# A change to a kernel

A Trainium2 kernel in Tile. Each change is traced through the code before it is run; then its result is given, and at the end why.

## The inputs

From the reference program:

~~~python
D_MODEL = 1024
BATCH = 1
SEQ = 512
DEPTH = 2
GRID_W = 64
CTX_LEN = 256
HEAD_DIM = 64
A_HEADS = 8
A_KV_HEADS = 2
A_WINDOW = 128
A_BLOCK = 128
B_HEADS = 8
NA_ROWS = 8
NA_COLS = 16
QA_W = A_HEADS * HEAD_DIM
KVA_W = A_KV_HEADS * HEAD_DIM
QKVB_W = B_HEADS * HEAD_DIM
EVEN_SPLITS = (QA_W, QA_W + KVA_W, QA_W + 2 * KVA_W, QA_W + 2 * KVA_W + QKVB_W, QA_W + 2 * KVA_W + 2 * QKVB_W)
EVEN_IN = QA_W + 2 * KVA_W + 3 * QKVB_W
EVEN_OUT = (A_HEADS + B_HEADS) * HEAD_DIM
C_HEADS = 16
C_Q_RANK = 384
C_KV_RANK = 256
C_NOPE = 64
C_ROPE = 32
C_V = 64
C_IN = C_Q_RANK + C_KV_RANK + C_ROPE
C_OUT = C_HEADS * C_V
Q_BLOCK = 128
D_FF = 4 * D_MODEL
N_EVEN = (DEPTH + 1) // 2
N_ODD = DEPTH // 2
ROPE_THETA = 10000.0
NORM_EPS = 1e-6
NEG_INF = -1e30
kernel_name = 'hybrid_prefix_dit_block'
~~~

The reference program's inputs, by name, type and shape:

~~~text
x: float32 [1, 512, 1024]
c: float32 [1, 1024]
ctx: float32 [1, 256, 1024]
c_ctx: float32 [1024]
ada_w: float32 [2, 1024, 6144]
ada_b: float32 [2, 6144]
norm_mix: float32 [2, 1024]
norm_mlp: float32 [2, 1024]
mlp_w1: float32 [2, 1024, 4096]
mlp_w2: float32 [2, 4096, 1024]
e_w_in: float32 [1, 1024, 2304]
e_w_out: float32 [1, 1024, 1024]
a_q_norm: float32 [1, 64]
a_k_norm: float32 [1, 64]
a_sink: float32 [1, 8]
b_q_norm: float32 [1, 64]
b_k_norm: float32 [1, 64]
b_rpb: float32 [1, 8, 15, 31]
o_w_in: float32 [1, 1024, 672]
o_qa_norm: float32 [1, 384]
o_kva_norm: float32 [1, 256]
o_w_uq: float32 [1, 384, 1536]
o_w_ukv: float32 [1, 256, 2048]
o_qn_nope: float32 [1, 64]
o_qn_rope: float32 [1, 32]
o_kn_nope: float32 [1, 64]
o_kn_rope: float32 [1, 32]
o_w_out: float32 [1, 1024, 1024]
~~~

## The kernel

This version passes the check below. Parts that the changes do not touch are left out, as marked.

~~~python
from collections import defaultdict
from contextlib import ExitStack
import numpy as np
import concourse.bass as bass
import concourse.tile as tile
from concourse import mybir
from concourse._compat import with_exitstack
F32 = mybir.dt.float32
F32R = mybir.dt.float32r
BF16 = mybir.dt.bfloat16
AF = mybir.ActivationFunctionType
ALU = mybir.AluOpType
AX = mybir.AxisListType
NL = 512
NCX = 256
NT = NL + NCX
EPS = 1e-6
RPB_PAD = 24
SEG = ((0, NL), (NL, NCX))
WCOLS = 1024
UNITS0_OF = {"kva": 0, "qa01": 1, "qa23": 2, "kqb0": 3, "kqb1": 4, "kqb2": 5, "kqb3": 6}
class Clock:
    LAG = {("pe", "act"): 0.2, ("pe", "dve"): 0.2, ("act", "pe"): 0.25, ("dve", "pe"): 0.25, ("pool", "pe"): 0.2,
           ("pool", "dve"): 0.08, ("dma", "pe"): 0.0, (None, "pe"): 0.0}
    def __init__(self):
        self.t = defaultdict(float)
        self._done = defaultdict(lambda: (0.0, None))
        self._used = defaultdict(lambda: (0.0, None))
# ... lines 29 to 37 left out
    def at(self, a, table, eng):
# ... lines 39 to 92 left out
class Engine:
    def __init__(self, eng, name, clock):
        self.eng, self.name, self.clock = eng, name, clock
# ... lines 96 to 102 left out
class Ring:
    def __init__(self, clock, pool, tags, shape, dtype=F32):
        self.clock, self.pool, self.shape, self.dtype = clock, pool, shape, dtype
        self.free = [(0.0, t) for t in tags]
        self.held, self.gone = {}, []
# ... lines 108 to 111 left out
    def get(self, name, shape=None, dtype=None):
        slot = min(self.free, key=lambda f: f[0])
        self.free.remove(slot)
        shape = list(shape or self.shape)
        if isinstance(slot[1], str):
            t = self.pool.tile(shape, dtype or self.dtype, tag=slot[1], bufs=1, name=name)
        else:
            t = slot[1][:, 0:int(np.prod(shape[1:]))]
            if len(shape) == 3:
                t = t.rearrange("p (a b) -> p a b", a=shape[1])
        self.clock.set_done(t, slot[0], None)
        self.clock.set_used(t, slot[0], None)
        self.held[t.tensor.name, t.offset] = slot[1]
        return t
    def put(self, t):
        slot = self.held.pop((t.tensor.name, t.offset))
        if not any(slot is g for g in self.gone):
            self.free.append((self.clock.used(t), slot))
    def drop(self, views):
        self.gone += views
        self.free = [f for f in self.free if not any(f[1] is g for g in views)]
    def give(self, other):
        slot = min(self.free, key=lambda f: f[0])
        self.free.remove(slot)
        other.free.append(slot)
class Need:
    def __init__(self, ring, n):
        self.ring, self.n = ring, n
    def ready(self):
        f = self.ring.free
        return sorted(x[0] for x in f)[self.n - 1] if len(f) >= self.n else None
class Slots:
    def __init__(self, tiles):
        self.free = list(tiles)
        self.gone = []
    def drop(self, t):
        self.gone.append(t)
        self.free = [f for f in self.free if f is not t]
    def ready(self):
        return 0.0 if self.free else None
    def get(self):
        return self.free.pop(0)
    def put(self, t):
        if not any(t is g for g in self.gone):
            self.free.append(t)
def begins(clock, wants):
    est = clock.t["pe"] + 0.03
    for d in wants:
# ... lines 160 to 162 left out
        elif hasattr(d, "ready"):
            r = d.ready()
            if r is None:
# ... lines 166 to 170 left out
def weave(clock, streams, always):
# ... lines 172 to 177 left out
    for g in streams:
        w = advance(g)
        if w is not None:
            live.append([g, w])
    while live:
        best = None
        for e in live:
            est = begins(clock, e[1])
            if est is not None and (best is None or est < best[0] - 1e-9):
                best = (est, e)
        assert best is not None, "no stream can go on"
# ... lines 189 to 191 left out
        if w is None:
# ... lines 193 to 195 left out
def chain(*gens):
    for g in gens:
        yield from g
@with_exitstack
def hybrid_block(
    ctx: ExitStack,
    tc: tile.TileContext,
    xT: bass.AP,
# ... lines 204 to 209 stand in the diff
    mlp_w2: bass.AP,
    e_w_in: bass.AP,
    e_w_out: bass.AP,
    gains: bass.AP,
    rows: bass.AP,
    rpb: bass.AP,
    e_w_v: bass.AP,
    o_w_in: bass.AP,
    o_w_qkv: bass.AP,
    o_w_out: bass.AP,
    ident_in: bass.AP,
    perm_in: bass.AP,
    rope_in: bass.AP,
    ropeq_in: bass.AP,
    rope96_in: bass.AP,
    wmask_in: bass.AP,
    nmask_in: bass.AP,
    out: bass.AP,
):
    nc = tc.nc
    ctx.enter_context(tc.manual_schedule())
# ... lines 231 to 233 left out
    sp = Engine(nc.sync, "sp", ck)
    mm = pe.matmul
    nc.scalar.preload_act_table_set("natural_log_exp_and_others")
    cp = ctx.enter_context(tc.tile_pool(name="cp", bufs=1))
    big = ctx.enter_context(tc.tile_pool(name="big", bufs=1))
    wp = ctx.enter_context(tc.tile_pool(name="wp", bufs=1))
    sm = ctx.enter_context(tc.tile_pool(name="sm", bufs=4))
    pp = ctx.enter_context(tc.tile_pool(name="pp", bufs=1, space=bass.MemoryType.PSUM))
    def area(tag):
        return big if tag in ("A", "B", "x") else late
# ... lines 244 to 247 left out
    def lazy(tag, n, shape):
        box = []
        def f():
            if not box:
                box.append(ring(late, tag, n, shape))
            return box[0]
        return f
    sqs, qgs = lazy("sq", 2, [128, NT]), lazy("qg", 5, [128, NT])
# ... lines 256 to 259 left out
    cc_sb = const(cc, "cc_sb", sp)
    x_sb = big.tile([128, 8, NT], F32, tag="x", name="x_in")
    xv, cv = xT.rearrange("(k p) t -> p k t", p=128), ctxT.rearrange("(k p) t -> p k t", p=128)
    for k in range(0, 8, 2):
        sp.dma_start(x_sb[:, k:k + 2, 0:NL], xv[:, k:k + 2])
        sp.dma_start(x_sb[:, k:k + 2, NL:NT], cv[:, k:k + 2])
    ident = const(ident_in, "ident")
    adab_sb = const(ada_b, "adab_sb")
    norms_sb = const(norms, "norms_sb")
    gains_sb = const(gains, "gains_sb")
    rows_sb = const(rows, "rows_sb")
# ... lines 271 to 282 left out
    def prepare_constants():
# ... lines 284 to 289 left out
        dve.tensor_scalar(nsink, sinks[:, :, None].to_broadcast([128, 8, 2]), -1.0, None, op0=ALU.mult)
        dve.tensor_copy(ident_b, ident)
    class Weights:
        def __init__(self, seq):
            self.seq, self.at = seq, 0
            self.raws = ring(wp, "raw", 3, [128, WCOLS])
            self.his = ring(wp, "wh", 3, [128, WCOLS], F32R)
            self.los = ring(wp, "wl", 3, [128, WCOLS], F32R)
            self.loaded, self.split = [], []
            self.spare, self.lent, self.lead = 0, 0, 1.5
        def load(self, most=9):
            while most > 0 and self.at < len(self.seq) and len(self.raws.free) > self.spare - self.lent:
                ap, name = self.seq[self.at]
                self.at += 1
                most -= 1
                n = ap.shape[1] * ap.shape[2] if len(ap.shape) == 3 else ap.shape[1]
                raw = self.raws.get(f"raw_{name}", [128, n])
                sp.dma_start(raw, ap.rearrange("p k m -> p (k m)") if len(ap.shape) == 3 else ap)
                self.loaded.append((raw, n, name))
        def pump(self, force=False, eng=None):
            while self.loaded and self.his.free and (
                    force or max(ck.done(self.loaded[0][0]), self.his.ready()) <= ck.t["pe"] + self.lead):
                raw, n, name = self.loaded.pop(0)
# ... lines 313 to 318 left out
                self.load()
        def take(self, name):
            if not self.split:
                self.load()
                self.pump(True)
            w = self.split.pop(0)
            assert w[2] == name, (w[2], name)
# ... lines 326 to 335 left out
    def copy(dst, src, psum=True):
        e = pick(src.free_size(), psum)
        if e is act:
            act.activation(dst, src, AF.Copy)
        else:
            dve.tensor_copy(dst, src)
# ... lines 342 to 345 left out
    def split(hi, lo, src, eng=None):
        copy(hi, src, False)
        (eng or pick2(src.free_size())).tensor_tensor(lo, src, hi.bitcast(F32), op=ALU.subtract)
    def hi_of(dst, src, g=None):
        e = pick(src.free_size(), True)
        if e is act:
            act.activation(dst, src, AF.Copy, scale=1.0 if g is None else g)
        elif g is None:
# ... lines 354 to 356 left out
    def lo_of(dst, src, hi, g=None):
        if g is None:
# ... lines 359 to 367 left out
        mm(ps, wh, ah, start=first, stop=False)
        mm(ps, wh, al, start=False, stop=False)
        mm(ps, wl, ah, start=False, stop=last)
# ... lines 371 to 373 left out
    def gemm(ps, w, a, kt=8):
# ... lines 375 to 379 left out
        mm(ps, ah, wh, start=first, stop=False)
        mm(ps, ah, wl, start=False, stop=False)
        mm(ps, al, wh, start=False, stop=last)
    UNITS0 = ["kva", "qa01", "vb0", "qa23", "kqb0", "kqb1", "vb1", "kqb2", "vb2", "kqb3", "vb3"]
    seq = []
    for i, u in enumerate(UNITS0):
        if u[0] == "v":
            seq.append((e_w_v[int(u[2])], u))
        else:
            seq += [(e_w_in[UNITS0_OF[u], j], f"{u}_{j}") for j in range(2)]
    seq += [(e_w_out[m], f"eo{m}") for m in range(8)]
    def mlp_seq(layer):
        for c in range(4):
            for f in range(8):
                yield mlp_w1[layer, c * 8 + f], f"w1_{layer}_{c}_{f}"
            for m in range(8):
                yield mlp_w2[layer, c, m], f"w2_{layer}_{c}_{m}"
    seq += list(mlp_seq(0))
    seq += [(o_w_in[t], f"oi{t}") for t in (3, 4, 0, 1, 2)]
    for i in range(4):
        seq += [(o_w_qkv[i, :, 0:896], f"kv{2 * i}")] + ([(o_w_in[5], "oi5")] if i == 0 else [])
        seq += [(o_w_qkv[i, :, 896:1664], f"uq{i}"), (o_w_qkv[i, :, 1664:2176], f"kv{2 * i + 1}")]
    seq += [(o_w_out[m], f"oo{m}") for m in range(8)]
# ... lines 403 to 472 stand in the diff
        for cond in range(2):
            dve.scalar_tensor_tensor(
                a[:, :, cond], sc[:, :, cond], 1.0, norms_sb[:, which, layer, :],
                op0=ALU.add, op1=ALU.mult)
        return a, mod[layer][:, 24 * which:24 * which + 8, :]
    def gate(layer, which):
        return mod[layer][:, 24 * which + 16:24 * which + 24, :]
    def rsq(parts, n, name, box):
        v = sm.tile([128, 32], F32, tag="v", name=f"v_{name}")
        for st, c0, inv in parts:
            dve.tensor_scalar(v[:, c0:c0 + st.free_size()], st, float(inv), EPS, op0=ALU.mult, op1=ALU.add)
# ... lines 484 to 488 left out
        w = sm.tile([128, 32], F32, tag="w", bufs=2, name=f"w_{name}")
        dve.tensor_tensor(w[:, 0:n], y0[:, 0:n], y0[:, 0:n], op=ALU.mult)
        dve.tensor_tensor(w[:, 0:n], w[:, 0:n], v[:, 0:n], op=ALU.mult)
        dve.tensor_scalar(w[:, 0:n], w[:, 0:n], -0.5, 1.5, op0=ALU.mult, op1=ALU.add)
# ... lines 493 to 502 left out
    def spread(r, y, t0, n, p=(0, 128)):
        for t in range(n // 128):
            c = t0 // 128 + t
            mm(r[p[0]:p[1], t * 128:(t + 1) * 128], y[:, c:c + 1].to_broadcast([128, p[1] - p[0]]), ident,
               start=True, stop=True, skip_group_check=True)
    class Fold:
        def __init__(self, mring, xt, T, cf, tags, name):
            self.x, self.T, self.cf, self.name, self.mring = xt, T, cf, name, mring
            self.hh = area(tags[0]).tile([128, 8, T + 2], F32R, tag=tags[0], name=f"hh_{name}")
            self.hl = area(tags[1]).tile([128, 8, T + 2], F32R, tag=tags[1], name=f"hl_{name}")
            b = cf[1]
            copy(self.hh[:, :, NL:NL + 2], b, False)
            dve.tensor_tensor(self.hl[:, :, NL:NL + 2], b, self.hh[:, :, NL:NL + 2].bitcast(F32), op=ALU.subtract)
            self.parts = [(0, 0, NL, 0)] + ([(1, NL, NCX, NL + 2)] if T == NT else [])
        def put(self, k):
            a = self.cf[0]
            for si, t0, n, c0 in self.parts:
                act.activation(self.hh[:, k, c0:c0 + n], self.x[:, k, t0:t0 + n], AF.Copy, scale=a[:, k, si:si + 1])
                dve.scalar_tensor_tensor(self.hl[:, k, c0:c0 + n], self.x[:, k, t0:t0 + n], a[:, k, si:si + 1],
                                         self.hh[:, k, c0:c0 + n].bitcast(F32), op0=ALU.mult, op1=ALU.subtract)
            sq = sqs().get(f"nsq_{self.name}{k}")
            act.activation(sq[:, 0:self.T], self.x[:, k, 0:self.T], AF.Square)
            if k == 0:
                self.acc = sq
            elif k < 7:
                pool.tensor_tensor(self.acc[:, 0:self.T], self.acc[:, 0:self.T], sq[:, 0:self.T], op=ALU.add)
                sqs().put(sq)
            else:
                dve.tensor_tensor(self.acc[:, 0:self.T], self.acc[:, 0:self.T], sq[:, 0:self.T], op=ALU.add)
                sqs().put(sq)
        def stat(self):
            nb = self.T // 128
            st = self.mring.get(f"nst_{self.name}", [128, 16])
# ... lines 536 to 539 left out
            self.mring.put(st)
            self.r = qgs().get(f"fr_{self.name}")
            return box[0]
        def spread(self, y):
            for si, t0, n, _ in self.parts:
                r = self.mring.get(f"nr_{self.name}{si}")
                spread(r, y, t0, n)
                copy(self.r[:, t0:t0 + n], r[:, 0:n])
                self.mring.put(r)
        def free(self):
            qgs().put(self.r)
        def segs(self):
            if self.T == NT:
                return [(NL, NCX + 2, [(1, NL, NCX, 2)], 0), (0, NL, [(0, 0, NL, 0)], None)]
            return [(256, 258, [(0, 256, 256, 0)], 256), (0, 256, [(0, 0, 256, 0)], None)]
        def evac(self, ps, seg, dst, box):
            _, _, parts, sh = seg
            if sh is not None:
# ... lines 558 to 562 left out
    class Half:
        def __init__(self, name, emit, locs, chunks, dst, ready, sdone=None, vdone=None, sink=None):
            self.name, self.emit, self.locs, self.chunks, self.dst, self.ready = name, emit, locs, chunks, dst, ready
            self.sdone, self.vdone, self.sink = sdone or (lambda: None), vdone or (lambda: None), sink
            self.vready = lambda: True
            self.scored = 0
            self.p = [None, None]
    class LazyV:
        def __init__(self, f):
            self.f = f
        def __getitem__(self, h):
            return self.f(h)
    def scores(halves, S, P, sums, h, turn):
        for i, hf in enumerate(halves):
# ... lines 577 to 607 left out
            for b in range(2):
                act.activation(p[:, b, 0:256], c[:, b, :], AF.Exp, bias=nm[:, b:b + 1],
                               accum_out=hf.sums[:, 0, h, b:b + 1])
            S.put(c)
            for s, b, w, _ in loc:
                act.activation(p[:, b, 256:256 + w], s, AF.Exp, bias=nm[:, b:b + 1],
                               accum_out=hf.sums[:, 1, h, b:b + 1])
# ... lines 615 to 623 left out
    def values(halves, M, O, P, PT, RB, sums):
        for hf in halves:
# ... lines 626 to 636 left out
            for ci in range(nch):
# ... lines 638 to 640 left out
                pt = M.get(f"pp_{hf.name}{ci}")
# ... lines 642 to 693 left out
    class Job:
        def __init__(self, name, ready=None):
            self.name, self.ready = name, ready or (lambda: True)
            self.done, self.early, self.prepped = False, False, False
        def prep(self, M):
            yield from ()
    class Wide(Job):
        def __init__(self, name, a, segs, ready=None):
            super().__init__(name, ready)
            self.a, self.segs = a, segs
# ... lines 704 to 758 left out
    def mixer0(hh, hl, ap, oT, proj, first, box):
        S, O, M, A = banks(0, 1, 2), banks(3), banks(6, 4, 5), banks(7)
        P = ring(ap, "P", 3, [128, 2, 648])
        PT = ring(ap, "PT", 3, [128, 512])
# ... lines 763 to 780 left out
        room = oT[:, 6:8, :].rearrange("p k t -> p (k t)")
        lent = [room[:, j * 512:(j + 1) * 512] for j in range(3)]
# ... lines 783 to 785 left out
        class Unit(Job):
            def __init__(self, name, tiles):
                super().__init__(name)
                self.early = True
                self.tiles = tiles
                self.normed = [t for t in tiles if t[0] != "v"]
                self.cw = 128 * len(self.normed)
                self.r, self.out = [], {}
# ... lines 794 to 895 left out
        class V(Wide):
            def __init__(self, i, box):
                super().__init__(f"vb{i}", (hh, hl), SEG)
                self.box = box
# ... lines 900 to 909 left out
            def finish(self, M):
                yield [VF]
                dst = VF.get(self.name)
                for i0 in (0, 4):
                    yield [self.vt, M]
                    pt = M.get(f"vtp_{self.name}{i0}", [128, 4, 128])
# ... lines 916 to 930 left out
        def qk(ps, h, q, qc, kd, kl, k0, n, last=True):
# ... lines 932 to 980 left out
        def na_pair(i):
# ... lines 982 to 984 left out
            class KQ(Unit):
                def gemm(self, M):
# ... lines 987 to 994 left out
                    yield from super().gemm(M)
                def prep(self, M):
                    if i == 0:
                        BT.free.append((ck.used(tab), "z1"))
                    yield [lambda: "toep" in box, BT]
                    box["b"] = BT.get(f"bt{i}")
                    for h in range(2):
                        bt = box["b"][:, h]
                        th = box["toep"][:, h * 480:h * 480 + 256].rearrange("p (r k j) -> p k r j", r=8, k=4)
                        for o0, k0, kn in ((0, 0, 4), (256, 1, 3), (448, 0, 3)):
                            v4 = lambda t: t[:, o0:o0 + kn * 64].rearrange("p (k r j) -> p k r j", k=kn, r=8)
                            pool.tensor_tensor(v4(bt), th[:, k0:k0 + kn], v4(nmask), op=ALU.add)
                    TO.put(box["toep"])
                    yield from super().prep(M)
# ... lines 1009 to 1031 left out
            for f in range(2):
                ns = (2 * f, 2 * f + 1)
                chunks = list(ctxc)
                for c, (c0, kn) in enumerate(((0, 64), (64, 128), (192, 128), (320, 128), (448, 64))):
                    bl = [n for n in ns if key0[n] <= c0 and c0 + kn <= key0[n] + nkey[n]]
                    if bl:
                        chunks.append((kn, vs(c, kn), bl[0] - ns[0], len(bl), [256 + c0 - key0[n] for n in bl]))
# ... lines 1039 to 1047 left out
            def dstc(o, r):
                dve.tensor_tensor(oT[:, 4 + i, NL:NT], o, r, op=ALU.mult)
# ... lines 1050 to 1063 left out
        add2 = PT.get("shift_p")
        copy(add2.rearrange("p (s n) -> p s n", s=2), first[6])
        for i in range(6):
            if i % 2 == 0:
                kva.r.append(RAW.get(f"ur_kva{i // 2}", [128, 2, 128]))
            y, add = box[0][:, i:i + 1], add2[:, (i // 4) * 256:(i // 4 + 1) * 256]
            for dst, c in ((kva.r[-1][:, i % 2, :], slice(0, 128)), (va[:, i, :], slice(128, 256))):
                dve.scalar_tensor_tensor(dst, first[i][:, c], y, add[:, c], op0=ALU.mult, op1=ALU.add)
        PT.put(add2)
        kva.done = True
        def masks():
            yield [lambda: ("kva", 0) in named, wm]
            dve.tensor_copy(wmask_b, wm)
            TO.put(wm)
            named["mask"] = True
        turn, end = [0], []
# ... lines 1080 to 1086 stand in the diff
    def mixer1(fold, proj, M):
        S, O = banks(), banks()
        def hand_over():
            yield [lambda: bool(lateP), M.need(4)]
            for r in (S, S, S, O):
                M.give(r)
        lr = big.tile([128, 2, 3072], F32R, tag="A", name="lr")
        kb = big.tile([128, 8, NT], F32R, tag="B", name="kb")
        zt = late.tile([128, 4096], F32, tag="oT1", name="zt")
# ... lines 1096 to 1099 left out
        tab = late.tile([128, 640], F32, tag="rope", name="ropeq")
# ... lines 1101 to 1105 left out
        sq_, qg_ = sqs(), qgs()
        R = slice(64, 96)
        a3 = (fold.hh, fold.hl)
        class Low(Wide):
            def __init__(self, name, k, nk, z, dst, gcol, rank, segs, sh):
                super().__init__(name, a3, segs)
                self.k, self.nk, self.z, self.dst, self.gcol, self.rank, self.sh = k, nk, z, dst, gcol, rank, sh
# ... lines 1113 to 1115 left out
            def evac(self, ps, seg):
                fold.evac(ps, seg, self.t, self.b)
# ... lines 1118 to 1120 left out
            def finish(self, M):
                T = self.dst[0].shape[2]
                z = self.z[:, self.k]
                qg_.put(self.t)
                yield [sq_]
                sq = sq_.get(f"lsq_{self.name}")
                act.activation(sq[:, 0:T], z, AF.Square)
# ... lines 1128 to 1131 left out
                dve.tensor_tensor(acc[:, 0:T], acc[:, 0:T], sq[:, 0:T], op=ALU.add)
                sq_.put(sq)
# ... lines 1134 to 1137 left out
                stats(st, acc, 0, 1, T // 128)
                sq_.put(acc)
                box = []
                yield from rsq([(st[:, 0:T // 128], 0, 1.0 / self.rank)], T // 128, self.name, box)
                M.put(st)
                for t0, n in SEG[:1 + (T == NT)]:
# ... lines 1144 to 1153 left out
        class Rot(Wide):
            def __init__(self):
                super().__init__("oi5", a3, fold.segs())
# ... lines 1157 to 1159 left out
            def evac(self, ps, seg):
                fold.evac(ps, seg, self.t, self.b)
# ... lines 1162 to 1164 left out
            def gemm(self, M):
                yield from super().gemm(M)
                fold.free()
# ... lines 1168 to 1218 left out
            pc = late.tile([128, 6 * NT + 1536], F32, tag="C", name="P1")
            pd = late.tile([128, 6144], F32R, tag="D", name="D1")
# ... lines 1221 to 1230 left out
            oh = big.tile([128, 12, NL], F32R, tag="A", name="oh1")
            return out_tile(), lambda k: oh[:, k, :], lambda k: oh[:, 8 + k, :] if k < 4 else lateP["ol"][:, k - 4, :]
        class SlotView:
            def __init__(self, key):
                self.key = key
            @property
            def free(self):
# ... lines 1238 to 1240 left out
            def get(self, name=None, shape=None):
                return lateP[self.key].get()
            def put(self, t):
                lateP[self.key].put(t)
        lent = []
        P, PT, Q = (SlotView(k) for k in ("P", "PT", "Q"))
# ... lines 1247 to 1250 left out
        class KV(Job):
            def __init__(self, i, box):
                super().__init__(f"kv{i}", lambda: "oi4" in named)
                self.i, self.box = i, box
# ... lines 1255 to 1281 left out
            def prep(self, M):
                raw = self.raw
# ... lines 1284 to 1295 left out
            def finish(self, M):
                raw = self.raw
# ... lines 1298 to 1311 left out
        class UQ(Job):
            def __init__(self, i, boxes):
                super().__init__(f"uq{i}", lambda: "oi2" in named)
                self.i, self.boxes = i, boxes
                self.raw = []
# ... lines 1317 to 1334 left out
            def prep(self, M):
# ... lines 1336 to 1349 left out
                for b, raw in enumerate(self.raw):
                    yield [sq_, y]
                    x = hd(raw)
# ... lines 1353 to 1355 left out
                    dve.tensor_tensor(xr, xr, r_qr[:, None, :].to_broadcast([128, 8, 32]), op=ALU.mult)
                    tu = sq_.get(f"tu_{self.name}{b}", [128, 2, 8, 32])
                    rotate(xr, qcos[:, 2 * b:2 * b + 2], qsin[:, 8 * b:8 * b + 8], tu[:, 0], tu[:, 1], 8)
                    sq_.put(tu)
            def finish(self, M):
                yield from self.out(0, M)
            def out(self, p, M):
                qs = []
                for h in range(2):
                    yield [Q, M] + self.raw
                    q = Q.get()
                    ps = M.get(f"qt_{self.name}{p}{h}")
                    c0 = (2 * p + h) * 96
                    for b in range(4):
                        pe.transpose(ps[0:96, b * 128:(b + 1) * 128], self.raw[b // 2][:, b % 2, c0:c0 + 96], ident)
# ... lines 1371 to 1375 left out
                if p == 1:
                    for r in self.raw:
                        qg_.put(r)
        class Second(Job):
            def __init__(self, uq):
                super().__init__(uq.name + "b")
                self.uq, self.done, self.prepped = uq, True, True
            def finish(self, M):
                yield from self.uq.out(1, M)
# ... lines 1385 to 1427 left out
                                   vdone))
        for i in range(8):
            pair(i)
        turn, end = [0], []
        W.lead = 2.0
        jobs[0].first(M, fold)
        proj.make = made
# ... lines 1435 to 1441 stand in the diff
    def add_res(xt, m, ps, g, t0, n, si):
        dve.scalar_tensor_tensor(xt[:, m, t0:t0 + n], ps[:, 0:n], g[:, m, si:si + 1], xt[:, m, t0:t0 + n],
                                 op0=ALU.mult, op1=ALU.add)
    class Out:
        def __init__(self, name, make, segs):
            self.name, self.make, self.segs = name, make, segs
            self.have, self.open = 0, []
# ... lines 1449 to 1454 left out
        def tile(self, M, m):
            wt = W.take(f"{self.name}{m}")
            return m, wt, [M.get(f"ps_{self.name}{m}{si}") for si in range(len(self.segs))]
# ... lines 1458 to 1461 left out
        def early(self, M, ms, ready, finished, keep):
            yield [ready]
            self.begin()
            for m in ms:
                yield [lambda: len(M.free) >= len(self.segs) + keep]
# ... lines 1467 to 1472 left out
                    yield [self.hi(k), self.lo(k), self.open[-1][1][1]]
                    self.mm(self.open[-1], k)
            yield [lambda: 7 in finished]
            for k in range(8):
                self.part(k)
            yield [self.hi(7), self.lo(7)]
# ... lines 1479 to 1485 stand in the diff
                else:
                    t = self.tile(M, m)
                    for k in range(8):
                        self.mm(t, k)
                for si, (t0, n) in enumerate(self.segs):
                    add_res(xt, m, t[2][si], g, t0, n, si)
                    M.put(t[2][si])
# ... lines 1493 to 1503 stand in the diff
        for c in range(4):
            uh = area(tags[0]).tile([128, 8, T], F32R, tag=tags[0], name=f"uh{layer}{c}")
            ul = area(tags[1]).tile([128, 8, T], F32R, tag=tags[1], name=f"ul{layer}{c}")
            for f in range(8):
                first = c == 0 and f == 0
                name = f"{layer}_{c}_{f}"
# ... lines 1510 to 1513 left out
                for seg in fold.segs():
                    ps = M.get(f"p1_{name}{seg[0]}")
                    a = cols((fold.hh, fold.hl), seg[0], seg[1])
# ... lines 1517 to 1519 left out
                if first:
                    y = fold.stat()
                    for ps, seg, a in pss:
                        mm3(ps[:, 0:seg[1]], w(7), a(7), False, True)
                    fold.spread(y)
                r = qgs().get(f"r_{name}")
                for ps, seg, _ in pss:
                    fold.evac(ps, seg, r, box)
                    M.put(ps)
                    for si, t0, n, o in seg[2]:
                        act.activation(r[:, t0:t0 + n], r[:, t0:t0 + n], AF.Relu, bias=box[0][:, si:si + 1])
                u = sqs().get(f"u_{name}")
                act.activation(u[:, 0:T], r[:, 0:T], AF.Square)
                qgs().put(r)
# ... lines 1534 to 1539 stand in the diff
                wts = [W.take(f"w2_{layer}_{c}_{m}") for m in ms]
                if c == 3 and ms[0] == 0 and nxt is not None:
                    nf = nxt()
                pss = {m: [M.get(f"p2_{layer}{c}{m}{si}") for si in range(len(segs))] for m in ms}
                for ks in (range(7), (7,)):
                    for m, wt in zip(ms, wts):
                        for ps, (t0, n) in zip(pss[m], segs):
                            for k in ks:
                                mm3(ps[:, 0:n], tile8(wt)(k), cols((uh, ul), t0, n)(k), k == 0, k == 7)
                for m, wt in zip(ms, wts):
                    for si, (t0, n) in enumerate(segs):
                        add_res(xt, m, pss[m][si], g, t0, n, si)
                        M.put(pss[m][si])
                    if c == 3:
                        if nxt is None:
                            sp.dma_start(out[m * 128:(m + 1) * 128, :], xt[:, m, 0:NL])
# ... lines 1556 to 1561 stand in the diff
    first = [t for ring_ in (banks(0, 1, 2, 3, 4, 5),) for t in (ring_.get(f"g_kva{i}", [128, 256]) for i in range(6))]
    with tc.tile_pool(name="az", bufs=1) as az:
        B = banks(6, 7)
        raws = {}
        azr = Ring(ck, az, [f"az{i}" for i in range(16)], [128, 1024])
        azq = Ring(ck, az, [f"aq{i}" for i in range(3)], [128, NT])
        azw = Ring(ck, az, [f"ar{i}" for i in range(2)], [128, 256])
        for e in (1, 0):
            for c in range(4):
# ... lines 1571 to 1583 stand in the diff
        bs = [az.tile([128, 8, 2], F32R, name=f"shift{i}") for i in range(2)]
        rr = az.tile([128, NT], F32, name="rr")
        rows_, held, box, wt = {}, {}, [], []
        w = lambda k: tuple(x[:, (k % 4) * 256:(k % 4 + 1) * 256] for x in wt[k // 4])
        parts_of = lambda t, k: [(t[:, k, t0:t0 + n], si, t0, n) for si, (t0, n) in enumerate(SEG)]
        def warm(n):
            ps = B.get("warm", [128, 128])
# ... lines 1591 to 1593 left out
        def part(e, c, fill=0):
            ps = B.get(f"ada_c{e}{c}", [128, 256])
            for half in range(2):
                if half and fill:
                    warm(fill)
                for g in range(4):
                    mm(ps[32 * g:32 * g + 32, :], sT[:, 4 * half + g, :], raws[e, c, half][:, g, :],
                       start=half == 0, stop=half == 1, skip_group_check=True)
            row = rows_[e, c] = azw.get(f"ada_row{e}{c}")
            act.activation(row, ps, AF.Copy)
            B.put(ps)
        def turn(e, c):
            row = rows_.pop((e, c))
            pt = held[e, c] = B.get(f"ada_pt{e}{c}", [128, 2, 128])
            for j in range(2):
                pe.transpose(pt[:, j, :], row[:, j * 128:(j + 1) * 128], ident)
            azw.put(row)
            m = sm.tile([128, 2, 2], F32, tag="mc", bufs=2, name=f"mc{e}{c}")
            dve.reduce_sum(m, pt.rearrange("p c (g o) -> p c o g", g=4)[:, :, 0:2, :], axis=AX.X)
            B.put(pt)
            k = slice(2 * c, 2 * c + 2)
            i = slice(8 * e + 2 * c, 8 * e + 2 * c + 2)
            dst = mod[0][:, i, :]
            dve.tensor_tensor(dst, m, adab_sb[:, 0, i][:, :, None].to_broadcast([128, 2, 2]), op=ALU.add)
            if e == 1:
                dve.scalar_tensor_tensor(coef[:, k, :], dst, 1.0, norms_sb[:, 0, 0, k][:, :, None].to_broadcast(
                    [128, 2, 2]), op0=ALU.add, op1=ALU.mult)
# ... lines 1621 to 1645 left out
        for k in range(8):
            sq = acc if k == 0 else azq.get(f"nsq_a0{k}")
            act.activation(sq, x_sb[:, k, :], AF.Square)
            if k:
                dve.tensor_tensor(acc, acc, sq, op=ALU.add)
                azq.put(sq)
        lead, W.lead = W.lead, -1e9
# ... lines 1653 to 1680 left out
        act.activation(rr[:, NL:NT], rs[1][:, 0:NCX], AF.Copy)
# ... lines 1682 to 1725 left out
        ps = B.get("shift_w", [2, 256])
# ... lines 1727 to 1734 left out
        first.append(pp.tile([128, 2, 256], F32, tag="b7", bufs=1, name="shift_p"))
        for si in range(2):
            mm(first[6][:, si, :], ident[0:2, si:si + 1].to_broadcast([2, 128]), sw[0:2, :], start=True, stop=True)
        whole(7)
        W.pump(True, dve)
        W.lead = lead
        W.pump(True)
    oT = big.tile([128, 8, NT], F32, tag="x", name="oT")
    ORDER = list(range(8))
    def made0():
        oh = big.tile([128, 8, NT], F32R, tag="A", name="oh0")
        ol = big.tile([128, 8, NT], F32R, tag="B", name="ol0")
        return oT, lambda k: oh[:, k, :], lambda k: ol[:, k, :]
    proj = Out("eo", made0, SEG)
    with tc.tile_pool(name="at0", bufs=1) as ap0:
        M0 = mixer0(hh, hl, ap0, oT, proj, first, box)
    late = ctx.enter_context(tc.tile_pool(name="late", bufs=1))
    x1 = big.tile([128, 8, NT], F32, tag="x", name="x1")
    for k in range(0, 8, 2):
# ... lines 1754 to 1762 stand in the diff
    proj.rest(M1, x1, gate(1, 0), fold)
    mlp(M1, 1, fold, x1, gate(1, 1), ("A", "oT1"), None)
def _constants():
    f = np.float32
    ident = np.eye(128, dtype=f)
    perm = np.zeros((128, 32), f)
    for m in range(32):
        perm[64 + (m ^ 8), m] = 1
    t = np.arange(NL)
    row, col = t // 64, t % 64
    def table(dim):
        half = dim // 4
        inv = (f(10000.0) ** (-np.arange(half, dtype=f) / f(half))).astype(f)
        c, s = np.zeros((dim, NL), f), np.zeros((dim, NL), f)
        for p, pos in enumerate((row, col)):
            ang = pos.astype(f)[None, :] * inv[:, None]
            b = p * 2 * half
            c[b:b + half] = np.cos(ang)
            c[b + half:b + 2 * half] = np.cos(ang)
            s[b:b + half] = -np.sin(ang)
            s[b + half:b + 2 * half] = np.sin(ang)
        return np.stack([c, s], 1)
    def tokens(tab):
        return tab.reshape(tab.shape[0], 2, 4, 128).transpose(3, 1, 2, 0)
    t64, t32 = tokens(table(64)), tokens(table(32))
    rope = np.concatenate([t64[:, 0].reshape(128, 256), np.repeat(t64[:, 1][:, :, None], 4, 2).reshape(128, 1024)], 1)
    ropeq = np.concatenate([t32[:, 0].reshape(128, 128), np.repeat(t32[:, 1][:, :, None], 4, 2).reshape(128, 512)], 1)
    neg = f(-1e30)
    i, j = np.arange(128)[:, None], np.arange(128)[None, :]
    wmask = np.stack([np.where(j >= i, f(0), neg), np.where(j <= i, f(0), neg)], 1).astype(f)
    def nm(cb, k0, kn):
        m = np.zeros((8, 16, kn, 8, 8), f)
        for qi in range(16):
            c = 16 * cb + qi
            c0 = min(max(c - 8, 0), 48)
            for kg in range(kn):
                for kj in range(8):
                    kc = 8 * (k0 + kg) + kj
                    if not c0 <= kc < c0 + 16:
                        m[:, qi, kg, :, kj] = neg
        return m.reshape(128, kn * 64)
    nmask = np.concatenate([nm(1, 1, 4), nm(0, 0, 3), nm(3, 5, 3)], 1)
    return {"ident_in": ident, "perm_in": perm, "rope_in": rope, "ropeq_in": ropeq, "rope96_in": table(32),
            "wmask_in": wmask, "nmask_in": nmask}
def _tiles(w, c=128):
    k, n = w.shape
    return w.reshape(k // 128, 128, n // c, c).transpose(2, 1, 0, 3)
def _layout(i):
    def pad(v):
        return np.concatenate([v, np.zeros(128 - v.shape[0], v.dtype)])
    d = {}
# ... lines 1814 to 1820 stand in the diff
    d["mlp_w2"] = np.stack([np.stack([_tiles(w[c * 1024:(c + 1) * 1024]) for c in range(4)]) for w in i["mlp_w2"]])
    t = _tiles(i["e_w_in"][0])
    units = [(4, 5), (0, 1), (2, 3)] + [(10 + j, 6 + j) for j in range(4)]
    d["e_w_in"] = np.stack([np.concatenate([t[a], t[b]], 2).reshape(128, 2, 4, 256).transpose(1, 0, 2, 3)
                            for a, b in units])
    d["e_w_v"] = t[14:18]
    d["e_w_out"] = _tiles(i["e_w_out"][0])
    two = lambda v: np.concatenate([v, v])
    kr = i["o_kn_rope"][0]
    cols = [two(i["a_q_norm"][0]), two(i["a_k_norm"][0]), two(i["b_q_norm"][0]), two(i["b_k_norm"][0]),
            two(i["o_kn_nope"][0]), pad(np.concatenate([i["o_qn_nope"][0], i["o_qn_rope"][0]])),
            np.concatenate([kr, kr, kr, kr])]
    cols += list(i["o_qa_norm"][0].reshape(3, 128)) + list(i["o_kva_norm"][0].reshape(2, 128))
    d["gains"] = np.stack(cols, 1)
    row = lambda v: np.broadcast_to(v.reshape(1, -1), (128, v.size))
    d["rows"] = np.concatenate([row(i["a_q_norm"]), row(i["a_k_norm"]), row(i["o_qn_rope"]), row(i["a_sink"])], 1)
    d["rpb"] = np.stack([np.pad(np.pad(i["b_rpb"][0], ((0, 0), (0, 0), (0, 1))).reshape(-1), RPB_PAD)[RPB_PAD + 7 - s:][:3840]
                         for s in range(16)])
    w = i["o_w_in"][0]
    d["o_w_in"] = _tiles(np.concatenate([w[:, 0:640], w[:, 576:672], w[:, 576:608]], 1))
    ukv = i["o_w_ukv"][0].reshape(256, 16, 2, 64)
    kv = np.concatenate([_tiles(ukv[:, :, s].reshape(256, 1024)) for s in range(2)], 3).reshape(8, 128, 512)
    uq = _tiles(i["o_w_uq"][0], 384).reshape(4, 128, 1152)
# ... lines 1844 to 1850 stand in the diff
    import concourse.bacc as _bacc
    from concourse.bass_utils import run_bass_kernel_spmd as _run
    laid = _layout({k: np.asarray(v) for k, v in inputs.items()})
    laid.update(_constants())
    nc = _bacc.Bacc("TRN2", target_bir_lowering=False, num_devices=1)
    arrays, args = {}, []
    for name in _INS:
        a = np.ascontiguousarray(laid[name])
# ... lines 1859 to 1864 left out
    return np.ascontiguousarray(r.results[0]["out_0_dram"].T)[None]
~~~

## The check

Each version is built for the chip and then run in the instruction-level simulator with its race detector on. The run must end, and the outputs must be finite and agree with the reference within bounds. A version can fail by a data race, a semaphore race, a deadlock, NaN or inf, wrong values, a read of memory that it has not written, or a refusal by the build. The simulator fills memory that was never written with NaN and refuses most reads of bytes that still belong to an earlier tile. Tile gives a tile its slot at its first write; tiles of one tag take their slots in the order in which the code first writes them, while other ready work may be reordered; a deadlock over slots is found when the kernel is built.

## Change 1, to the kernel above

~~~diff
--- before.py
+++ after.py
@@ -204,6 +204,7 @@
     ctxT: bass.AP,
     cc: bass.AP,
     ada_w: bass.AP,
+    ada_t: bass.AP,
     ada_b: bass.AP,
     norms: bass.AP,
     mlp_w1: bass.AP,
@@ -403,70 +404,102 @@
     seq += list(mlp_seq(1))
     W = Weights(seq)
     sT = cp.tile([128, 8, 32], F32, name="sT")
+    srow = ctx.enter_context(tc.tile_pool(name="dp", bufs=1, space=bass.MemoryType.DRAM)).tile([2, 1024], F32, name="srow")
     mod = [cp.tile([128, 48, 2], F32, name=f"mod{i}") for i in range(2)]
     def silu():
         dve.memset(sT, 0.0)
+        dve.memset(mod[1], 0.0)
         e_c = sm.tile([128, 8, 2], F32, tag="ec", bufs=1, name="e_c")
         act.activation(e_c, cc_sb, AF.Exp, scale=-1.0)
         dve.tensor_scalar(e_c, e_c, 1.0, None, op0=ALU.add)
         r_c = sm.tile([128, 8, 2], F32, tag="rc", bufs=1, name="r_c")
         dve.reciprocal(r_c, e_c)
         dve.tensor_tensor(sT[:, :, 0:2], cc_sb, r_c, op=ALU.mult)
-    def ada_load(ring_, layer, j, e, k):
-        raw = ring_.get(f"ada_raw{layer}{j}{e}{k}", [128, 4, 256])
+    def ada_load(ring_, j, e, k):
+        raw = ring_.get(f"ada_raw{j}{e}{k}", [128, 4, 256])
         c = j * 2048 + e * 1024
-        sp.dma_start(raw, ada_w[layer, k * 128:(k + 1) * 128, c:c + 1024].rearrange("p (g c) -> p g c", g=4))
+        sp.dma_start(raw, ada_w[k * 128:(k + 1) * 128, c:c + 1024].rearrange("p (g c) -> p g c", g=4))
         return raw
     def ada_mm(ps, e, k, raw):
         for g in range(4):
             mm(ps[32 * g:32 * g + 32, e * 256:(e + 1) * 256], sT[:, k, :], raw[:, g, :],
                start=(k == 0), stop=(k == 7), skip_group_check=True)
-    def ada_finish(ps, mring, rows_, layer, j):
-        e0, n = 0, 2
-        row = rows_.get(f"ada_row{layer}{j}{e0}", [128, 256 * n])
-        copy(row, ps[:, 256 * e0:256 * (e0 + n)])
+    def ada_finish(ps, mring, rows_, j, n):
+        row = rows_.get(f"ada_row{j}", [128, 256 * n])
+        copy(row, ps[:, 0:256 * n])
         yield [row, mring]
-        pt = mring.get(f"ada_pt{layer}{j}{e0}", [128, 2 * n, 128])
+        pt = mring.get(f"ada_pt{j}", [128, 2 * n, 128])
         for c in range(2 * n):
             pe.transpose(pt[:, c, :], row[:, c * 128:(c + 1) * 128], ident)
         rows_.put(row)
-        c0 = 16 * j + 8 * e0
+        c0 = 16 * j
         view = lambda t: t.rearrange("p (e g c) -> p e g c", e=n, g=4)
         for cond in range(2):
             dve.tensor_tensor(
-                view(mod[layer][:, c0:c0 + 8 * n, cond]),
+                view(mod[0][:, c0:c0 + 8 * n, cond]),
                 pt.rearrange("p (e c) (g o) -> p o e g c", e=n, g=4)[:, cond],
-                view(adab_sb[:, layer, c0:c0 + 8 * n]),
+                view(adab_sb[:, 0, c0:c0 + 8 * n]),
                 op=ALU.add,
             )
         mring.put(pt)
     def ada_stream(bank, mring, rows_, parts, depth=1):
-        steps = [(layer, j, e, k) for layer, j in parts for e in range(2) for k in range(8)]
+        steps = [(j, e, k, n) for j, n in parts for e in range(n) for k in range(8)]
         W.spare = depth
         raws, nxt, ps = [], 0, None
-        for layer, j, e, k in steps:
+        for j, e, k, n in steps:
             while nxt < len(steps) and len(raws) < depth:
                 if not W.raws.free:
                     if raws:
                         break
                     yield [lambda: len(W.raws.free) > 0]
-                raws.append(ada_load(W.raws, *steps[nxt]))
+                raws.append(ada_load(W.raws, *steps[nxt][:3]))
                 W.lent += 1
                 nxt += 1
             yield [raws[0]] + ([bank] if ps is None else [])
             if ps is None:
-                ps = bank.get(f"ada_ps{layer}{j}")
+                ps = bank.get(f"ada_ps{j}")
             raw = raws.pop(0)
             ada_mm(ps, e, k, raw)
             W.raws.put(raw)
             W.lent -= 1
-            if k == 7 and e == 1:
+            if k == 7 and e == n - 1:
                 yield [rows_]
-                yield from ada_finish(ps, mring, rows_, layer, j)
+                yield from ada_finish(ps, mring, rows_, j, n)
                 bank.put(ps)
                 ps = None
         W.spare = 0
         W.load()
+    class Dots:
+        def __init__(self):
+            self.todo = [(0, c, 2) for c in range(40, 48)] + [(1, c, 2) for c in range(16)]
+            self.todo += [(1, c, 1) for c in range(16, 48)]
+            self.at, self.raw = 0, None
+            room = late.tile([128, 3, 1024], F32, tag="oT1", name="dots")
+            self.row, self.junk = room[:, 0:2], room[:, 2]
+            sp.dma_start(self.row, srow[None, :, :].to_broadcast([128, 2, 1024]))
+            W.spare = 1
+        def tick(self):
+            if self.raw is not None:
+                layer, c, n = self.todo[self.at]
+                for cond in range(n):
+                    dve.scalar_tensor_tensor(self.junk, self.raw, 1.0, self.row[:, cond], op0=ALU.mult, op1=ALU.mult,
+                                             accum_out=mod[layer][:, c, cond:cond + 1])
+                W.raws.put(self.raw)
+                W.lent -= 1
+                self.raw = None
+                self.at += 1
+                if c % 8 == 7:
+                    m = mod[layer][:, c - 7:c + 1, 0:n]
+                    dve.tensor_tensor(m, m, adab_sb[:, layer, c - 7:c + 1][:, :, None].to_broadcast([128, 8, n]),
+                                      op=ALU.add)
+            if self.at < len(self.todo):
+                if W.raws.free:
+                    self.raw = W.raws.get(f"dot_raw{self.at}", [128, 1024])
+                    sp.dma_start(self.raw, ada_t[self.at])
+                    W.lent += 1
+            elif W.spare:
+                W.spare = 0
+                W.load()
     def coefs(layer, which):
         a = cp.tile([128, 8, 2], F32, name=f"coef{layer}{which}")
         sc = mod[layer][:, 24 * which + 8:24 * which + 16, :]
@@ -1080,7 +1113,7 @@
         weave(ck, [masks(), lend(S, M, 3, lambda: turn[0] == 2 * len(halves)),
                    scores(halves, S, P, SU, 0, turn), scores(halves, S, P, SU, 1, turn), finishes(jobs, M),
                    preps(jobs, M), values(halves, M, O, P, PT, RB, SU),
-                   chain(ada_stream(A, M, PT, [(0, 1), (0, 2), (1, 0)], 2), lend(A, M, 1, lambda: True)),
+                   chain(ada_stream(A, M, PT, [(1, 2), (2, 1)], 2), lend(A, M, 1, lambda: True)),
                    gemms(jobs[1:], M, end), proj.early(M, (0, 1), lambda: bool(end), finished, 1)], W.pump)
         O.give(M)
         return M
@@ -1435,7 +1468,6 @@
         weave(ck, [hand_over(), lend(S, M, 3, lambda: turn[0] == 2 * len(halves)),
                    values(halves, M, O, P, PT, RB, SU), scores(halves, S, P, SU, 0, turn), finishes(fins, M), preps(jobs, M),
                    scores(halves, S, P, SU, 1, turn), gemms(jobs[1:], M, end),
-                   ada_stream(M, M, sq_, [(1, 1), (1, 2)], 2),
                    proj.early(M, (0, 1, 2), lambda: bool(end), finished, 2)], W.pump)
         O.give(M)
         return M
@@ -1479,7 +1511,7 @@
             for t in self.open:
                 self.mm(t, 7)
                 W.release(t[1])
-        def rest(self, M, xt, g, fold):
+        def rest(self, M, xt, g, fold, dots=None):
             for m in range(8):
                 if m < len(self.open):
                     t = self.open[m]
@@ -1493,11 +1525,13 @@
                 fold.put(m)
                 if m >= len(self.open):
                     W.release(t[1])
+                if dots:
+                    dots.tick()
     def lend(S, M, n, done):
         for _ in range(n):
             yield [lambda: done() and len(S.free) > 0]
             S.give(M)
-    def mlp(M, layer, fold, xt, g, tags, nxt):
+    def mlp(M, layer, fold, xt, g, tags, nxt, dots=None):
         T = fold.T
         segs = SEG[:1 + (T == NT)]
         nf = None
@@ -1534,6 +1568,8 @@
                 split(uh[:, f, 0:T], ul[:, f, 0:T], u[:, 0:T])
                 sqs().put(u)
                 W.release(wt)
+                if dots:
+                    dots.tick()
             if c == 3:
                 fold.free()
             for ms in ((0, 1), (2,), (3,), (4,), (5,), (6,), (7,)):
@@ -1556,6 +1592,8 @@
                         else:
                             nf.put(m)
                     W.release(wt)
+                    if dots:
+                        dots.tick()
         return nf
     hh = big.tile([128, 8, NT], F32R, tag="A", name="hh_a0")
     hl = big.tile([128, 8, NT], F32R, tag="B", name="hl_a0")
@@ -1571,13 +1609,15 @@
                 for half in range(2):
                     raw = azr.get(f"ada_raw{e}{c}{half}", [128, 4, 256])
                     col = e * 1024 + c * 256
-                    sp.dma_start(raw, ada_w[0, half * 512:(half + 1) * 512, col:col + 256].rearrange(
+                    sp.dma_start(raw, ada_w[half * 512:(half + 1) * 512, col:col + 256].rearrange(
                         "(g p) n -> p g n", p=128))
                     raws[e, c, half] = raw
                 if e == 1 and c in (0, 2):
                     W.load(1)
         W.load()
         silu()
+        for o in range(2):
+            sp.dma_start(srow[o].rearrange("(k p) -> p k", p=128), sT[:, :, o])
         prepare_constants()
         coef = cp.tile([128, 8, 2], F32, name="coef_a0")
         shift = mod[0][:, 0:8, :]
@@ -1754,9 +1794,11 @@
         sp.dma_start(x1[:, k:k + 2, 0:NL], xv[:, k:k + 2])
         sp.dma_start(x1[:, k:k + 2, NL:NT], cv[:, k:k + 2])
     fold = Fold(M0, x1, NT, coefs(0, 1), ("C", "D"), "m0")
-    proj.rest(M0, x1, gate(0, 0), fold)
+    dots = Dots()
+    proj.rest(M0, x1, gate(0, 0), fold, dots)
     fold = mlp(M0, 0, fold, x1, gate(0, 1), ("A", "B"),
-               lambda: Fold(M0, x1, NT, coefs(1, 0), ("C", "D"), "a1"))
+               lambda: Fold(M0, x1, NT, coefs(1, 0), ("C", "D"), "a1"), dots)
+    assert dots.at == len(dots.todo)
     proj = Out("oo", None, SEG[:1])
     M1 = mixer1(fold, proj, M0)
     fold = Fold(M1, x1, NL, coefs(1, 1), ("B", "C"), "m1")
@@ -1814,7 +1856,8 @@
     d["xT"] = i["x"][0].T
     d["ctxT"] = i["ctx"][0].T
     d["cc"] = np.stack([i["c"][0].reshape(8, 128).T, i["c_ctx"].reshape(8, 128).T], 2)
-    d["ada_w"] = i["ada_w"]
+    d["ada_w"] = i["ada_w"][0, :, 0:5120]
+    d["ada_t"] = np.concatenate([i["ada_w"][0, :, 5120:].T, i["ada_w"][1].T]).reshape(56, 128, 1024)
     d["ada_b"] = i["ada_b"].reshape(2, 48, 128).transpose(2, 0, 1)
     d["norms"] = np.stack([i["norm_mix"].reshape(2, 8, 128), i["norm_mlp"].reshape(2, 8, 128)], 0).transpose(3, 0, 1, 2)
     d["mlp_w1"] = np.stack([_tiles(w) for w in i["mlp_w1"]])
@@ -1844,7 +1887,7 @@
     d["o_w_qkv"] = np.concatenate([kv[0::2], uq[:, :, 768:], uq[:, :, 0:768], kv[1::2]], 2)
     d["o_w_out"] = _tiles(i["o_w_out"][0])
     return d
-_INS = ["xT", "ctxT", "cc", "ada_w", "ada_b", "norms", "mlp_w1", "mlp_w2", "e_w_in", "e_w_out", "gains", "rows", "rpb",
+_INS = ["xT", "ctxT", "cc", "ada_w", "ada_t", "ada_b", "norms", "mlp_w1", "mlp_w2", "e_w_in", "e_w_out", "gains", "rows", "rpb",
         "e_w_v", "o_w_in", "o_w_qkv", "o_w_out", "ident_in", "perm_in", "rope_in", "ropeq_in", "rope96_in",
         "wmask_in", "nmask_in"]
 def kernel(**inputs):
~~~

### Trace

1. Hunks in order.
- New DRAM input `ada_t`.
- New DRAM tile `srow` [2,1024]; `dve.memset(mod[1], 0.0)`; `ada_load`, `ada_finish`, `ada_stream` lose `layer`, and the last two gain `n`; class `Dots` (tile `dots` [128,3,1024], pool `late`, tag "oT1"; ring `W.raws`; `accum_out` into `mod`).
- mixer0: parts become `[(1, 2), (2, 1)]`, bank A.
- mixer1: `ada_stream` removed (rings M, `sq_`).
- `rest` and `mlp` call `dots.tick()` at three places.
- Prologue loads index the 2-D `ada_w`; two DMAs copy `sT[:, :, o]` to `srow[o]`.
- `Dots()` built before `proj.rest`; assert after `mlp`.
- Layout: `ada_w` = layer 0, columns 0:5120; `ada_t` [56,128,1024]; `_INS`.

2. `ada_w` bounds. The prologue reaches `col` = 1024+768, +256 = 2048. The stream has (j=1,e=0) c=2048, (1,1) c=3072, (2,0) c=4096..5120, which ends exactly at 5120. Steps: 16+8 = 24.

3. `ada_finish` with n=1, j=2. `row` is [128,256] from `ps[:, 0:256]`, written by `ada_mm` with e=0, `start` at k=0 in each of four quadrants. `pt` is [128,2,128], both slices transposed. c0=32 writes `mod[0][:, 32:40]`. The view gives [p,1,4,2] on both sides; chunk 2g+c sits at transposed slice c, column 32g+cond. `ps[:, 256:512]` is not read. Finish fires at `k == 7 and e == n - 1`, the last step. Consistent.

4. Who writes `mod`, and when is it read? `mod[0]`: 0:16 prologue, 16:32 j=1, 32:40 j=2, 40:48 dots. `gate(0,0)` reads 16:24, `coefs(0,1)` reads 24:40, all from mixer0. `gate(0,1)` reads 40:48. `ada_t` rows: 1024 columns of layer 0 give entries 0..7 (c=40..47), 6144 of layer 1 give entries 8..55 (c=0..47). `todo` has 8+16+32 = 56 entries in that order, so `ada_t[self.at]` matches.

5. Tick count. `rest`: 8. `mlp`: per c, 8 (f loop) + 8 (`W.release(wt)` per m, at the indent of `if c == 3:`) = 16, so 64; total 72. Tick 1 only loads; tick t finishes entry t−2 if no load is skipped. Entry 7 and its bias add come at tick 9 (c=0, f=0). The first `add_res` with `gate(0,1)` is traced after tick 16: slack of 7 skips. Entry 23 (`mod[1]` 8:16 bias) finishes at tick 25; `nxt()` runs `coefs(1,0)` after tick 8+48+8 = 64. Entry 55 finishes at tick 57, slack 15.

6. Can `W.raws.free` be empty at a tick? `load` runs while `len(free) > spare - lent`. With spare=1, lent=0 it leaves one slot. With lent=1 it may take all, but the tick then puts its own raw back and takes a slot at once, with no `load` between. Only the start is open: `W.spare = 0; W.load()` at the end of `ada_stream` may have filled all three raws. The first pump frees one and, with spare=1, `load` leaves it. Each m from 2 on in `rest` takes and releases weights; `release` and the put in `pump` are left out. One or two skips fit the slack. At tick 57 `at` = 56, spare returns to 0, and the assert holds. `W` has two raws meanwhile, and `take` forces `load` and `pump(True)`; when `split` and `loaded` are both empty, two raws are free with lent=1, so it loads.

7. Partly written `mod[1]`. For c≥16 only cond 0 is written. `gate(1,0)`, `gate(1,1)` go to `add_res` with `SEG[:1]`, si=0. `coefs(1,1)` loops `for cond in range(2)` over 32:40, and `Fold` copies `b` = 24:32 with both conds into `hh[:, :, NL:NL + 2]`. Does cond 1 come up NaN? `dve.memset(mod[1], 0.0)` writes it before any tick, so it is 0. With T=NL, both segs use part si=0 and `box[0][:, si:si + 1]`. The bias add slices `0:n`, leaving cond 1 at zero. Closed by the memset.

8. `mod[0][:, 40:48]` has no memset. Does `accum_out` write or add to the destination? The Trainium skill, "VectorE: DVE Perf Modes", describes such an op as a main instruction plus an accumulator read whose output is the destination, so it is a write. Each [128,1] element for both conds is written before the bias add `m = m + adab` reads it, a same-engine dependency on one tile, which Tile tracks. Whether the builder accepts `accum_out` on `scalar_tensor_tensor`, and with which reduction, the Trainium skill does not say; the printed code uses it only on `act.activation`. The `Engine` and `Clock` wrappers that see the keyword are left out.

9. Operands of the dot. `raw`, `row[:, cond]`, `junk` are fp32 SBUF [128,1024] starting at partition 0, so both inputs start in one quadrant. The value is (raw·1.0)·row summed over 1024: partition p holds weight column c·128+p, `row` holds silu(c) in order k·128+p, as `"(k p) -> p k"` lays it. That equals `mod[p, c, cond]`. The DVE neighbours share only `junk` (write after write) and `mod`.

10. `srow` stores. `sT[:, :, 0:2]` is written by `silu()` just above. Source `sT[:, :, o]` steps 32 elements, destination steps 128 for k. The Trainium skill, "DMA: Bandwidth & Descriptors", says a non-contiguous last dim lowers to one descriptor per element: 128×8 = 1024 per DMA, far below 65,535 per engine. It names this slow, not illegal. Both sides are F32, so no cast on SP. Each destination element is named once. Whether the builder demands a flag for such a pattern is not decided by any printed line; no other printed DMA has this form, so a refusal here is possible.

11. `srow` load. It reads what two earlier DMAs wrote, and the same queue does not order them. `srow` is a pool tile from `tc.tile_pool(... DRAM)`, so the read-after-write is tracked like any tile's. The source broadcasts over 128 partitions, and a source may repeat. Both rows are fully written: 2×1024.

12. Tag "oT1". `dots` is 3×4096 = 12,288 B per partition; `zt` is 4096×4 = 16,384 B, and `ul1*` [128,8,512] is also 16,384 B. The tag is sized to the maximum, so `late` does not grow. First-write order: `dots`, then `zt` in mixer1. The last access of `dots` is about tick 57, inside `mlp` layer 0, traced before `zt`, so `zt` waits on an earlier instruction only. No cycle. Tags "A","B","C","D" in that phase are other slots. `srow` costs no SBUF.

13. Removed stream in mixer1. It took an M bank, `sq_` slots and raws, and set `W.spare`, `W.load()`. Its removal frees resources; `mod[1]` is complete before mixer1 is traced. In mixer0 the stream shrinks from 48 steps to 24, so `lend(A, M, 1, ...)` hands bank 7 over earlier, after `bank.put(ps)`. `first[6]` in "b7" was copied out before the weave. Raw slots pass through `tile(tag=...)`, so reuse waits on release.

14. Weighing. Indices, write-before-read, slots and tick counts all close. What stays open are two builder acceptances: the element-wise `srow` store, met first at trace time, then `accum_out` on `scalar_tensor_tensor`; neither is shown refused by a printed line or a stated rule. The riskiest new access is the read of `mod[1]` cond 1 by `coefs(1,1)` and `Fold`, closed by `dve.memset(mod[1], 0.0)`. The forecast is a pass, with a build refusal as the main alternative.

Verdict before the run: it passes the check (chance of passing: 62 in 100).

### Result

The version passed the check. It also gave the right result on a Trainium2 chip.

## Why change 1 passed

A near version read memory that it had not written, or went out of bounds:

~~~text
RuntimeError: Attempt to read data for sbuf tensor mod1_108 (id: 22) accessed memory that's partially uninitialized
~~~

From that version to this one:

~~~diff
--- before.py
+++ after.py
@@ -409,4 +409,5 @@
     def silu():
         dve.memset(sT, 0.0)
+        dve.memset(mod[1], 0.0)
         e_c = sm.tile([128, 8, 2], F32, tag="ec", bufs=1, name="e_c")
         act.activation(e_c, cc_sb, AF.Exp, scale=-1.0)
@@ -1798,4 +1799,5 @@
     fold = mlp(M0, 0, fold, x1, gate(0, 1), ("A", "B"),
                lambda: Fold(M0, x1, NT, coefs(1, 0), ("C", "D"), "a1"), dots)
+    assert dots.at == len(dots.todo)
     proj = Out("oo", None, SEG[:1])
     M1 = mixer1(fold, proj, M0)
~~~

The weakest place is condition 1 of `mod[1]` for chunks 16 to 47. `Dots` computes only condition 0 there, `[(1, c, 1) for c in range(16, 48)]`, and its bias add slices `0:n`, so `mod[1][:, 16:48, 1]` has no writer among the dots. `coefs(1, 1)` still reads it: `for cond in range(2)` covers the scale chunks 32:40, and `Fold` copies the shift 24:32 with both conditions in `copy(self.hh[:, :, NL:NL + 2], b, False)`.

`dve.memset(mod[1], 0.0)` in `silu()` writes the whole tile before the first `dots.tick()`, so these reads find zeros. With T = NL the parts use si = 0, so cond 1 of the scale coefficient is not read again. Cond 1 of the shift is read again: it also enters `hl`, and the segment `(256, 258, ...)` feeds it to the `mlp` matmuls as the last column of `ps`. The printed Relu bias takes only `box[0][:, si:si + 1]` with si = 0, and the body of `evac` between them is left out.

The near version lacked the memset and stopped on a read of `mod1_108`, "partially uninitialized". The rule comes from the check and the message: most reads of bytes never written are refused, even when the value is unused. The message names the tensor, not the instruction. The reader is likely one of the two above. The near version on a chip: not run. Stale bytes there would likely stay in unused columns.

The trace in hindsight. The forecast was right, and step 7 decided it by tying the unwritten cond 1 of `mod[1]` to `dve.memset(mod[1], 0.0)`. The result settles both open doubts: the build accepts `accum_out` on `scalar_tensor_tensor` (step 8) and the element-wise `srow` stores (step 10). The correct chip run also shows that `mod[0][:, 40:48]` comes out right without a memset. Step 6 rested on left-out lines (`release`, the put in `pump`) and guessed one or two skipped ticks. The run shows only that the slack of 7 and 15 ticks sufficed. Step 7's claim that cond 1 goes unused leaned partly on the left-out body of `evac`.

To carry over. When a change stops computing part of a tile because its values are not needed, list every remaining reader of that tile, including loops over all indices and whole-slice copies, and check that each byte they touch still has a writer.
